# A change to a kernel

A Trainium2 kernel in raw Bass. Each change is traced through the code before it is run; then its result is given, and at the end why.

## The inputs

From the reference program:

~~~python
D_MODEL = 1024
BATCH = 1
SEQ = 512
DEPTH = 2
HEAD_DIM = 64
N_HEADS_MOBA = 8
N_HEADS_DIL = 8
N_HEADS_EVEN = N_HEADS_MOBA + N_HEADS_DIL
EVEN_WIDTH = N_HEADS_EVEN * HEAD_DIM
MOBA_BLOCK = 256
MOBA_TOPK = 3
MOBA_Q_CHUNK = 32
DIL_PAIRS = ((128, 1), (512, 4), (2048, 16))
N_HEADS_DIFF = 8
DIFF_HEAD_DIM = 64
DIFF_WIDTH = N_HEADS_DIFF * 2 * DIFF_HEAD_DIM
DIFF_Q_BLOCK = 128
DIFF_EPS = 1e-5
D_FF = 2816
CONV_WIDTH = 3
ROPE_THETA = 10000.0
NORM_EPS = 1e-6
N_EVEN = (DEPTH + 1) // 2
N_ODD = DEPTH // 2
f32 = jnp.float32
RET_HEADS = 4
RET_QK_DIM = 128
RET_V_DIM = 256
MLSTM_HEADS = 4
MLSTM_QK_DIM = 128
MLSTM_V_DIM = 256
CONV_WIDTH_2 = 4
CHUNK = 128
D_FF_2 = -(-8 * D_MODEL // (3 * 256)) * 256
ROPE_BASE = 10000.0
NORM_EPS_2 = 1e-5
DEEPNORM_ALPHA = (2 * DEPTH) ** 0.25
DEEPNORM_BETA = (8 * DEPTH) ** -0.25
RET_QK = RET_HEADS * RET_QK_DIM
RET_V = RET_HEADS * RET_V_DIM
ML_QK = MLSTM_HEADS * MLSTM_QK_DIM
ML_V = MLSTM_HEADS * MLSTM_V_DIM
def setup_inputs(seed=0):
    out = dict(first_inputs(seed))
    for name, value in second_inputs(seed + 1).items():
        if name != "x":
            out[name + "_2"] = value
    return out
def setup_inputs(seed=0):
    import zlib
    import numpy as np
    out = dict(_drawn_inputs(seed))
    spreads = {}
    factors = {'odd_lambda_q1': 3.726,
     'odd_lambda_k2': 8.0,
     'b_merge_2': 8.0,
     'conv_b_2': 8.0,
     'ret_norm_g_2': 36.179,
     'mlstm_norm_g_2': 34.876}
    for name, (base, spread) in spreads.items():
        noise = np.random.default_rng([zlib.crc32(name.encode()), seed]).standard_normal(out[name].shape)
        drawn = base * np.exp(spread * noise) if base else spread * noise
        out[name] = __import__('jax').numpy.asarray(drawn.astype(out[name].dtype))
    for name, factor in factors.items():
        out[name] = (out[name] * factor).astype(out[name].dtype)
    return out
~~~

## The kernel

This version passes the check below. Parts that the changes do not touch are left out, as marked.

~~~python
import math
from contextlib import ExitStack
import numpy as np
import concourse.bass as bass
from concourse import mybir
from concourse.alu_op_type import AluOpType as ALU
F32 = mybir.dt.float32
F32R = mybir.dt.float32r
BF16 = mybir.dt.bfloat16
ACT = mybir.ActivationFunctionType
AX_X = mybir.AxisListType.X
P = 128
S = 512
D = 1024
DT = D // P
TB = S // P
D_FF = 2816
FT = D_FF // P
# ... lines 19 to 24 left out
LAMBDA_INIT = 0.8 - 0.6 * math.exp(-0.3 * 1)
TRI = [sum((TB - j) * P for j in range(b)) for b in range(TB)]
TRQ = [sum((j + 1) * P for j in range(b)) for b in range(TB)]
TRI_N = TB * (TB + 1) // 2 * P
def columns(sizes):
    at, out = 0, {}
    for name, n in sizes:
        out[name] = (at, n)
        at += n
    return out, at
PARAMS, N_PARAMS = columns(
    [("even_norm", DT), ("odd_norm", DT), ("ffn_norm0", DT), ("ffn_norm1", DT), ("final_norm", DT), ("subln", 1)]
    + [(f"{n}{l}", c) for l in range(2) for n, c in (
        ("fconv_w", 3 * 2 * FT), ("fconv_b", 2 * FT))]
    + [("lambdas", 4 * HD)]
    + [(f"{n}{l}", c) for l in range(2) for n, c in (
        ("w_if", DT * 36), ("b_i", 1), ("b_f", 1), ("b_merge", 2 * DT), ("mconv_w", 4 * DT), ("mconv_b", DT),
# ... lines 42 to 48 stand in the diff
def weight_units():
    out = []
    def fm(name, layer, k, c0, c1):
        for c in range(c0, c1, 256):
            for k0 in range(0, k // P, 4):
                out.append((name, layer, k0, min(4, k // P - k0), c, 256))
    def tm(name, layer, k, c0, c1):
        for c in range(c0, c1, 512):
            for k0 in range(0, k // P, 2):
                out.append((name, layer, k0, 2, c, 512))
# ... lines 59 to 64 left out
    tm("even_w_in", 0, D, 2 * D, 3 * D)
# ... lines 66 to 68 left out
    tm("odd_w_qkv", 0, D, 2 * D, 3 * D)
    fm("odd_w_out", 0, D, 0, D)
    ffn(1)
    for l in range(2):
        rq, rv, rg, mqk, mv, mo, ga, gb = 0, 1024, 2048, 3072, 4096, 5120, 6152, 7176
        fm("w_in_2", l, D, rq, rq + 1024)
        tm("w_in_2", l, D, rv, rv + 1024)
        fm("w_in_2", l, D, mqk, mqk + 1024)
        tm("w_in_2", l, D, mv, mv + 1024)
# ... lines 78 to 94 left out
K = 1024
UNITS = weight_units()
N_UNITS = len(UNITS)
UNIT_AT = np.cumsum([0] + [u[3] * u[5] * P for u in UNITS]).tolist()
class Flows:
    def __init__(self, make):
        self.make, self.sems, self.count, self.at, self.final = make, {}, {}, {}, False
# ... lines 102 to 105 left out
    def restart(self):
        self.count, self.final = {}, True
    def mark(self, flow, *keys, by=1):
        self.count[flow] = self.count.get(flow, 0) + by
        for key in keys:
            self.at[flow, key] = self.count[flow]
        return self.sem(flow), by
    def after(self, flow, key):
        value = self.at.get((flow, key), 0)
        assert value or not self.final, (flow, key)
        return self.sem(flow), value
class Counting:
# ... lines 118 to 124 stand in the diff
        self.engine, self.passed = engine, {}
    def wait_ge(self, sem, value):
        if value > self.passed.get(sem.name, 0):
            self.passed[sem.name] = value
            self.engine.wait_ge(sem, value)
class Memory:
    def __init__(self, nc, banks):
        self.bank = banks
        base = -(-nc.sbuf_base // 64) * 64
        h, big = base + 16 * K, base + 48 * K
        ring = big + 96 * K
        at = lambda name, shape, dt, offset: nc.alloc_sbuf_tensor_at(name, shape, dt, offset=offset)
# ... lines 137 to 142 left out
        self.scr = [at(f"scratch{i}", [P, S], F32, big + 88 * K + 2 * K * i) for i in range(4)]
        small_at = [ring + 44 * K]
        def small(name, cols, dt=F32):
            t = at(name, [P, cols], dt, small_at[0])
            small_at[0] += -(-cols * (2 if dt == BF16 else 4) // 32) * 32
            assert small_at[0] <= nc.sbuf_usable_end
            return t
        self.par = small("params_sb", N_PARAMS)
# ... lines 151 to 162 stand in the diff
            self.q[st] = at(f"q_{st}", [P, DT, S], F32, big)
            self.k[st] = at(f"k_{st}", [P, DT, S], F32, big + 16 * K)
            self.o_hi[st] = at(f"o_hi_{st}", [P, DT, S], F32R, big)
            self.o_lo[st] = at(f"o_lo_{st}", [P, DT, S], F32R, big + 16 * K)
            self.v[st] = at(f"v_{st}", [P, TB, D], F32, big + 32 * K)
            prob_at = [big + kb * K for kb in (48, 53, 58, 63)] + [h, h + 5 * K]
            self.prob[st] = [at(f"prob{i}_{st}", [P, TRI_N], F32, a) for i, a in enumerate(prob_at)]
            self.prob_t[st] = [at(f"probt{i}_{st}", [P, TRI_N], F32, big + (68 + 5 * i) * K) for i in range(4 if st == "e" else 2)]
            self.rope[st] = at(f"rope_{st}", [P, 2 * S], F32, big + 80 * K)
        self.hid_hi = [at(f"hid_hi_{i}", [P, FT, S], F32R, big) for i in range(4)]
        self.hid_lo = [at(f"hid_lo_{i}", [P, FT, S], F32R, big + 44 * K) for i in range(4)]
        two = lambda name, shape, dt, offset: [at(f"{name}{i}", shape, dt, big + offset) for i in range(DEPTH)]
        self.tm = {"r": two("ret_tm", [P, TB, D], F32, 0), "m": two("ml_tm", [P, TB, D], F32, 16 * K)}
# ... lines 176 to 183 left out
        self.sm_m = [two(f"sm_ml{j}_", [P, TRI_N], F32, 48 * K + 512 + 5 * K * j) for j in range(2)]
        self.gates_t = two("gates_t", [P, TRI_N], F32, 58 * K + 512)
        self.row = [two(f"row{j}_", [NH2, S], F32, (80 + 2 * j) * K) for j in range(4)]
        self.select = self.scr[5][0:NH2, :]
        self.z_hi = two("z_hi", [P, DT, S], F32R, 32 * K)
        self.z_lo = two("z_lo", [P, DT, S], F32R, 48 * K)
        self.y_ret = two("y_ret", [P, DT, S], F32, 64 * K)
        self.mix_hi = two("mix_hi", [P, DT, S], F32R, 0)
# ... lines 192 to 199 stand in the diff
table = lambda tables, name: tables[:, TABLES[name][0]:sum(TABLES[name])]
HEAD_BATCHES = {5: (0, 3), 8: (3, 6), 10: (6, 8)}
class Panels:
    def __init__(self, next_unit):
        self.next_unit, self.turn = next_unit, 0
    def fm(self, tiles, k_tiles, tile0=0, beside=None):
        for panel in range(tiles // 2):
            for _ in range(-(-k_tiles // 4)):
# ... lines 208 to 214 left out
    def tm(self, beside):
# ... lines 216 to 223 left out
def attention_steps(st):
    for n in range(1, DT + 3):
# ... lines 226 to 228 left out
        for kb in reversed(range(TB)):
            if n <= DT and kb:
                yield "normalise", n - 1, kb - 1
            if n + 1 < DT:
                yield "scores", n + 1, kb
            if 2 <= n < DT + 2:
                yield "values", n - 2, kb
            if n <= DT:
                yield "transpose", n - 1, kb
            if st == "d" and n >= 3 and kb == 2:
                yield "head_squares", n - 3, None
            if kb:
# ... lines 241 to 246 left out
def pe_program(e, fl, m):
    w = Once(e)
    mark, after, bank = fl.mark, fl.after, m.bank
    freed = [None] * 8
    at = {"unit": 0, "turn": 0}
    def bank_is_free(b):
        if freed[b]:
            w.wait_ge(*after(*freed[b]))
# ... lines 255 to 260 left out
    def gemm_fm(st, tiles, k_tiles, hi, lo, ready, evacuated, tile0=0, beside=None, after_panel=None):
        for panel in range(tiles // 2):
# ... lines 263 to 266 left out
            while kt < k_tiles:
# ... lines 268 to 271 left out
                for k in range(nk):
                    w.wait_ge(*after(ready[0], (ready[2], kt)))
                    w.wait_ge(*after(ready[1], (ready[2], kt)))
                    for step, (wt, a) in enumerate(((wh, hi), (wh, lo), (wl, hi))):
                        for j, b in enumerate(banks):
# ... lines 277 to 281 left out
                mm.then_inc(*mark("gemm", ("unit", u), *[("tile", st, f0 + j) for j in range(2) if kt == k_tiles]))
# ... lines 283 to 285 left out
            for j, b in enumerate(banks):
                freed[b] = evacuated(f0 + j)
            if after_panel and panel == 0:
                after_panel()
    def gemm_tm(st, hi, lo, ready, evacuated, beside):
        for panel in range(2):
            for kt0 in range(0, DT, 2):
# ... lines 293 to 295 left out
                for k in range(2):
# ... lines 297 to 299 left out
                    for pair in ((0, 1), (2, 3)):
                        for step, (a, wt) in enumerate(((hi, wh), (lo, wh), (hi, wl))):
                            for t in pair:
# ... lines 303 to 306 left out
                                if step == 2 and kt == DT - 1:
                                    keys = [("tm", st, panel, t)] + [("unit", u)] * (t == 3)
                                    mm.then_inc(*mark("gemm", *keys))
                                    freed[t] = evacuated(panel, t)
                if kt != DT - 1:
                    mm.then_inc(*mark("gemm", ("unit", u)))
# ... lines 313 to 315 left out
    def keep_clock(n):
        w.wait_ge(*after("masks", 0))
        bank_is_free(SPARE)
        for _ in range(n):
            e.matmul(bank[SPARE][:, :], m.ident_bf, m.causal_t_bf, start=True, stop=True)
    def sum_square(tile, first, last, *keys):
        w.wait_ge(*after("small_in", 2))
        bank_is_free(SUMSQ)
        for tb in range(TB):
            mm = e.matmul(bank[SUMSQ][:, tb:tb + 1], tile[:, tb * P:(tb + 1) * P], m.ones[:, 0:1],
                          start=first and tb == 0, stop=last, skip_group_check=True)
        mm.then_inc(*mark("sumsq", *keys))
    def flush_squares(st):
# ... lines 329 to 333 left out
        freed[SUMSQ] = ("root", st)
# ... lines 335 to 337 left out
        e.matmul(bank[SPREAD][:, :], m.ones[:, :], m.tally[:, :], start=True, stop=True).then_inc(*mark("spread", st))
    def spread_for_products(st):
        spread_diagonal(st)
        freed[SPREAD] = ("r_bc", st)
    def attention(st):
        q, k, v, prob, prob_t = m.q[st], m.k[st], m.v[st], m.prob[st], m.prob_t[st]
        results = 2 if st == "e" else 1
        turn = {"s": 0, "t": 0}
        def scores(g, i, score_banks=(0, 1, 2, 3)):
# ... lines 347 to 368 stand in the diff
                turn["t"] += 1
                slot = (2 * g + c) % len(prob)
                bank_is_free(b)
                for i in range(kb, TB):
                    w.wait_ge(*after("normed", (st, 2 * g + c, i)))
                    t = e.transpose(bank[b][:, (i - kb) * P:(i - kb + 1) * P],
                                    prob[slot][:, TRQ[i] + kb * P:TRQ[i] + (kb + 1) * P], m.ident[:, :])
                t.then_inc(*mark("transposed", (st, g, c, kb)))
                freed[b] = ("probt_act" if (kb + c) % 2 == 0 else "probt_dve", (st, g, c, kb))
        def values(g, kb):
            b, width = 6 + g % 2, P // results
# ... lines 380 to 382 left out
            for c in range(results):
                w.wait_ge(*after("probt_act" if (kb + c) % 2 == 0 else "probt_dve", (st, g, c, kb)))
                o = e.matmul(bank[b][c * width:(c + 1) * width, kb * P:S], v[:, kb, g * P + c * width:g * P + (c + 1) * width],
                             prob_t[(g * results + c) % len(prob_t)][:, TRI[kb]:TRI[kb] + (TB - kb) * P],
                             start=kb == TB - 1, stop=kb == 0, skip_group_check=True)
                if kb == 0:
                    o.then_inc(*mark("values", (st, g, c)))
            if kb == 0:
                freed[b] = ("o_copy", g) if st == "d" else ("o_lo", (st, g))
        def head_squares(n):
# ... lines 393 to 396 left out
            for tb in range(TB):
                mm = e.matmul(bank[b][:, tb:tb + 1], m.scr[4 + n % 2][:, tb * P:(tb + 1) * P], m.ones[:, 0:1],
                              start=tb == 0, stop=True, skip_group_check=True)
            mm.then_inc(*mark("headsq", n))
            freed[b] = ("head_sums", n)
        def finish_heads(f0, f1):
            yield
            for f in range(f0, f1):
# ... lines 405 to 411 left out
                freed[b] = ("head_y", f)
            yield
        def early_scores():
            yield
            for g in range(2):
                for i in reversed(range(TB)):
                    scores(g, i, (4, 5, 6, 7))
# ... lines 419 to 429 left out
        for what, g, i in attention_steps(st):
            if what == "scores":
                scores(g, i)
# ... lines 433 to 454 left out
    for layer, st in enumerate("ed"):
# ... lines 456 to 461 left out
    freed[SPREAD] = ("x_normed", ("r0", DT - 1))
    keep_clock(12)
    def layer_norm(st, last, clock_after):
# ... lines 465 to 473 left out
        for n, (f, flow) in enumerate(((3, "centred_sq"), (0, "sq_pool"), (4, "sq_dve"), (6, "sq_dve"))):
# ... lines 475 to 477 left out
        freed[SUM] = ("centred", (st, DT - 1))
        freed[SUMSQ] = ("root", st)
        keep_clock(9)
        spread_diagonal(st)
        freed[SPREAD] = ("x_normed", (st, DT - 1))
        if clock_after:
            keep_clock(12)
    for layer in range(DEPTH):
        L = str(layer)
        st = "r" + L
        ready = ("h_hi", "h_lo", st)
        def products(kind, h, score_banks, prepare_banks):
            if kind == "m":
                b = prepare_banks[h % 2]
                w.wait_ge(*after("row_max", L))
                w.wait_ge(*after("tables_in", "select" + L))
# ... lines 494 to 506 left out
            for sb in range(TB):
                b, width = score_banks[sb % 2], (TB - sb) * P
                bank_is_free(b)
                e.matmul(bank[b][:, 0:width], k_h[:, sb * P:(sb + 1) * P], q_h[:, sb * P:S],
                         start=True, stop=True).then_inc(*mark("scores", (kind + L, h, sb)))
# ... lines 512 to 514 left out
        def outputs(kind, h):
# ... lines 516 to 524 left out
            for tb in range(TB):
# ... lines 526 to 532 left out
                freed[b] = ("out_row" if kind == "r" else "out_den", (kind + L, h, tb))
# ... lines 534 to 553 left out
        freed[GB] = ("row_z", L)
# ... lines 555 to 564 left out
        freed[6] = ("floor", L)
        gemm_tm("mv" + L, m.h_hi, m.h_lo, ready, lambda panel, t: ("v_act" if t % 2 else "v_dve", ("m" + L, panel, t)), begin("m"))
        finish("m")
        def gated(kind, name):
            late = []
            def transposes():
                for f in late:
# ... lines 572 to 574 left out
                    for i in range(TB):
                        tr = e.transpose(bank[b][:, i * P:(i + 1) * P], m.tm[kind][layer][:, i, f * P:(f + 1) * P], m.ident[:, :])
                    tr.then_inc(*mark("tm_turned", (kind + L, f)))
                    freed[b] = ("z_m", (kind + L, f))
# ... lines 579 to 597 left out
def act_program(e, fl, m, x_in):
    w = Once(e)
    mark, after, bank, scr, stats = fl.mark, fl.after, m.bank, m.scr, m.stats
    at = {"unit": 0, "split": 0}
    def split_unit():
        u = at["split"]
        if u < N_UNITS:
            n = UNITS[u][3] * UNITS[u][5]
            w.wait_ge(*after(f"raw_landed{u % RAW}", u))
            if u >= HL:
                w.wait_ge(*after("gemm", ("unit", u - HL)))
# ... lines 609 to 622 left out
    def root(st, eps, summed):
        w.wait_ge(*after("sumsq", summed))
        e.activation(stats[:, 208:212], bank[SUMSQ][:, 0:TB], ACT.Sqrt, bias=m.eps[:, eps:eps + 1],
                     scale=1.0 / D).then_inc(*mark("root", st))
# ... lines 627 to 629 left out
    def residual(gemm, st, k_tiles, gain, beside=None):
        for tiles in walk.fm(DT, k_tiles, beside=beside):
            if gain:
                for f, _ in tiles:
                    w.wait_ge(*after("x_new", (gemm, f)))
                    e.activation(m.h_hi[:, f, :], m.x[:, f, :], ACT.Copy, scale=m.p(gain, f)).then_inc(*mark("h_hi", (st, f)))
            for f, _ in tiles:
                w.wait_ge(*after("x_new", (gemm, f)))
                square(st, f)
    def attention(st):
        prob, prob_t, v = m.prob[st], m.prob_t[st], m.v[st]
        results = 2 if st == "e" else 1
        def scores(g, i):
# ... lines 643 to 656 stand in the diff
            for c in range(results):
                b = 4 + turn["t"] % 2
                turn["t"] += 1
                if (kb + c) % 2 == 0:
                    w.wait_ge(*after("transposed", (st, g, c, kb)))
                    if g >= 2:
                        w.wait_ge(*after("values", (st, g - 2, c)))
                    if st == "e" and g == 1:
                        w.wait_ge(*after("roped", ("ek", DT - 1)))
                    width = (TB - kb) * P
                    e.activation(prob_t[(g * results + c) % len(prob_t)][:, TRI[kb]:TRI[kb] + width], bank[b][:, 0:width],
                                 ACT.Copy).then_inc(*mark("probt_act", (st, g, c, kb)))
        def values(g):
            b = 6 + g % 2
            w.wait_ge(*after("values", (st, g, results - 1)))
# ... lines 672 to 679 left out
        def finish_heads(f0, f1):
            inv_head = stats[:, 128 + TB * f0:128 + TB * f1]
            w.wait_ge(*after("head_sums", f1 - 1))
            e.activation(inv_head, inv_head, ACT.Sqrt, bias=m.eps[:, 1:2], scale=1.0 / P).then_inc(*mark("head_root", f0))
# ... lines 684 to 690 left out
        def early_scores():
            yield
            for g in range(2):
                for i in reversed(range(TB)):
                    scores(g, i)
# ... lines 696 to 708 left out
        if st == "d":
            w.wait_ge(*after("lam_sums", 0))
            e.activation(stats[:, 202:204], stats[:, 200:202], ACT.Exp).then_inc(*mark("lam_exp", 0))
        score_banks = (4, 5, 6, 7)
        for panel in walk.tm(early_scores()):
            for t in (1, 3):
                w.wait_ge(*after("gemm", ("tm", st + "v", panel, t)))
                e.activation(v[:, t, panel * 512:(panel + 1) * 512], bank[t][:, :], ACT.Copy,
                             scale=stats[:, 208 + t:209 + t]).then_inc(*mark("v_act", (st, panel, t)))
        score_banks = (0, 1, 2, 3)
        finishing = iter(())
        for what, g, i in attention_steps(st):
            if what == "scores":
                scores(g, i)
# ... lines 723 to 739 left out
    def conv_ffn(tag, st):
        def last_tap(f, channels, t):
            e.activation(scr[t][:, :], scr[4 + f % 2][:, :], ACT.Identity, bias=m.p("fconv_b" + tag, channels),
                         scale=m.p("fconv_w" + tag, 2 * 2 * FT + channels)).then_inc(*mark("last_tap", (tag, channels)))
# ... lines 744 to 765 left out
    def ffn(tag):
        for panel in range(FT // 2):
            for tiles in walk.fm(2, DT, 2 * panel):
                for f, b in tiles:
                    w.wait_ge(*after("gemm", ("tile", "g" + tag, f)))
# ... lines 771 to 777 left out
    def layer_norm(st, gain, shift, split):
# ... lines 779 to 783 left out
        for f in range(DT):
            w.wait_ge(*after("x_normed", (st, f)))
            if split:
                e.activation(m.h_hi[:, f, :], scr[f % 4][:, :], ACT.Identity,
                             bias=m.p(shift, f)).then_inc(*mark("h_hi", (st, f)))
            e.activation(m.x[:, f, :], scr[f % 4][:, :], ACT.Identity, bias=m.p(shift, f)).then_inc(*mark("x_shifted", (st, f)))
    def keep_odd(dst, key, panel, width):
        for t in (1, 3):
            w.wait_ge(*after("gemm", ("tm", ("rv" if key == L else "mv") + L, panel, t)))
            for j in range(2):
                c0 = (2 * panel + j) * width
                copy = e.activation(dst[:, t, c0:c0 + DV], bank[t][:, j * DV:(j + 1) * DV], ACT.Copy)
            copy.then_inc(*mark("v_act", (key, panel, t)))
# ... lines 797 to 805 left out
    def gates(h, b):
# ... lines 807 to 810 left out
        for sb in range(TB):
            bias = stats[:, 64 + sb * NH2 + h:65 + sb * NH2 + h]
            c0, width = sb * P, (TB - sb - 1) * P
# ... lines 814 to 823 left out
    def gated(kind, func):
# ... lines 825 to 830 left out
        for panel in range(DT // 2):
            for tiles in walk.fm(2, DT, 2 * panel):
                for f, b in tiles:
                    w.wait_ge(*after("gemm", ("tile", ("rg" if kind == "r" else "mo") + L, f)))
# ... lines 835 to 842 left out
    def merge_gates(kind, panel):
        for tiles in walk.fm(2, DT, 2 * panel):
            for f, b in tiles:
                w.wait_ge(*after("gemm", ("tile", ("ga" if kind == "r" else "gb") + L, f)))
# ... lines 847 to 850 left out
                e.activation(scr[f % 2][:, :], bank[b][:, :], ACT.Sigmoid,
                             bias=m.p("b_merge" + L, (kind == "m") * DT + f)).then_inc(*mark("merge_gate", (kind + L, f)))
    for f in range(DT):
        e.dma_start(m.x[:, f, :], x_in[:, f, :]).then_inc(*mark(f"x_in{f}", 0, by=16))
    w.wait_ge(*after("gains_in", 0))
    for f in range(DT):
# ... lines 857 to 859 left out
        e.activation(m.h_hi[:, f, :], m.x[:, f, :], ACT.Copy, scale=m.p("even_norm", f)).then_inc(*mark("h_hi", ("e", f)))
# ... lines 861 to 864 left out
    for n, st in enumerate("ed"):
# ... lines 866 to 873 left out
    for layer in range(DEPTH):
        L = str(layer)
        for tiles in walk.fm(DT, DT):
            for f, b in tiles:
                w.wait_ge(*after("gemm", ("tile", "qk" + L, f)))
# ... lines 879 to 887 left out
        e.activation(stats[:, 32:48], stats[:, 0:32].rearrange("p (c two) -> p c two", two=2)[:, :, 1], ACT.Sqrt,
                     bias=m.eps[:, 1:2]).then_inc(*mark("head_root", "r" + L))
# ... lines 890 to 894 left out
        e.activation(a_row[R, :], bank[7][R, :], ACT.Identity, bias=bi).then_inc(*mark("row_i", L))
        e.activation(z[R, :], bank[7][32:36, :], ACT.Identity, bias=bf).then_inc(*mark("row_z", L))
        w.wait_ge(*after("row_minus", L))
        e.activation(tmp, tmp, ACT.Exp).then_inc(*mark("row_exp", L))
        w.wait_ge(*after("row_exp", L))
        e.activation(tmp, tmp, ACT.Ln, bias=m.ones[R, 0:1]).then_inc(*mark("row_ln", L))
        for tiles in walk.fm(DT, DT):
            for f, b in tiles:
                w.wait_ge(*after("gemm", ("tile", "mqk" + L, f)))
# ... lines 904 to 906 left out
            for f, _ in tiles:
# ... lines 908 to 910 left out
                e.activation(scr[f % 2][:, :], scr[2 + f % 2][:, :], ACT.Identity, bias=m.p("mconv_b" + L, f),
                             scale=m.p("mconv_w" + L, 3 * DT + f)).then_inc(*mark("mqk_tap3", (L, f)))
# ... lines 913 to 916 left out
        e.activation(stats[:, 80:96].rearrange("p (h t) -> p t h", h=NH2), bank[6][:, 16:32].rearrange("p (t h) -> p t h", t=TB),
                     ACT.Exp).then_inc(*mark("floor", L))
        for panel in walk.tm(early_gates()):
# ... lines 920 to 943 left out
def dve_program(e, fl, m):
    w = Once(e)
    mark, after, bank, scr, stats = fl.mark, fl.after, m.bank, m.scr, m.stats
    at = {"unit": 0, "split": 0}
# ... lines 948 to 961 left out
    def diagonals(st):
        r_col = stats[:, 208:212]
        w.wait_ge(*after("root", st))
        e.reciprocal(r_col, r_col).then_inc(*mark("r_col", st))
# ... lines 966 to 969 left out
    def residual(gemm, st, k_tiles, scale, gain=None, beside=None):
        for tiles in walk.fm(DT, k_tiles, beside=beside):
            for f, b in tiles:
                w.wait_ge(*after("gemm", ("tile", gemm, f)))
                e.scalar_tensor_tensor(m.x[:, f, :], m.x[:, f, :], scale, bank[b][:, :],
                                       ALU.mult, ALU.add).then_inc(*mark("x_new", (gemm, f)))
# ... lines 976 to 982 left out
    def add_swapped():
        for key, f, dst, sin in swapped:
# ... lines 985 to 988 left out
            e.tensor_tensor(dst, dst, sw[:, :], ALU.add).then_inc(*mark("roped", (key, f)))
        swapped.clear()
    def times_cos(key, tiles, dst, rope, copied):
        add_swapped()
        for f, _ in tiles:
            w.wait_ge(*after(copied, (key, f)))
            w.wait_ge(*after("tables_in", ("rope", key[0])))
            e.tensor_tensor(dst(f), scr[f % 2][:, :], rope[:, 0:S], ALU.mult).then_inc(*mark("cos", (key, f)))
            swapped.append((key, f, dst(f), rope[:, S:2 * S]))
    def attention(st):
        q, k, v, prob, prob_t = m.q[st], m.k[st], m.v[st], m.prob[st], m.prob_t[st]
        results = 2 if st == "e" else 1
        def rope(key, dst, scale, beside, first):
            for tiles in walk.fm(DT, DT, beside=beside):
# ... lines 1003 to 1005 left out
                for f, b in tiles:
                    w.wait_ge(*after("gemm", ("tile", key, f)))
                    w.wait_ge(*after("r_bc", st))
                    if f >= 2 or key[1] == "k":
                        before = (key, f - 2) if f >= 2 else (st + "q", DT - 2 + f)
                        w.wait_ge(*after(f"halves_swapped{f % 2}", before))
                        w.wait_ge(*after("cos", before))
                    e.scalar_tensor_tensor(scr[f % 2][:, :], bank[b][:, :], scale, m.r_bc[:, :],
                                           ALU.mult, ALU.mult).then_inc(*mark("rope_t", (key, f)))
                times_cos(key, tiles, lambda f: dst[:, f, :], m.rope[st], "rope_t")
# ... lines 1016 to 1024 stand in the diff
                n = 2 * g + c
                w.wait_ge(*after("exp", (st, n, 0)))
                e.reciprocal(m.col(n, 2, 0, TB), m.col(n, 1, 0, TB)).then_inc(*mark("inv", (st, n)))
            if st == "d":
                w.wait_ge(*after("inv", (st, n)))
                w.wait_ge(*after("lam", 0))
                e.tensor_scalar(m.col(n, 2, 0, TB), m.col(n, 2, 0, TB), stats[:, 205:206], None,
                                ALU.mult).then_inc(*mark("inv", (st, n)))
        def normalise(g, i):
            n = 2 * g
            p0, p1 = (prob[(n + c) % len(prob)][:, TRQ[i]:TRQ[i] + (i + 1) * P] for c in range(2))
            w.wait_ge(*after("inv", (st, n + 1)))
            if st == "e":
                e.tensor_scalar(p0, p0, m.col(n, 2, i), None, ALU.mult).then_inc(*mark("normed", (st, n, i)))
                e.tensor_scalar(p1, p1, m.col(n + 1, 2, i), None, ALU.mult).then_inc(*mark("normed", (st, n + 1, i)))
            else:
                e.tensor_scalar(p1, p1, m.col(n + 1, 2, i), None, ALU.mult).then_inc(*mark("second_map", (st, n, i)))
                w.wait_ge(*after("second_map", (st, n, i)))
                e.scalar_tensor_tensor(p0, p0, m.col(n, 2, i), p1, ALU.mult, ALU.add).then_inc(*mark("normed", (st, n, i)))
        def transpose(g, kb):
            for c in range(results):
                b = 4 + turn["t"] % 2
                turn["t"] += 1
                if (kb + c) % 2:
                    w.wait_ge(*after("transposed", (st, g, c, kb)))
# ... lines 1050 to 1053 left out
                    width = (TB - kb) * P
                    e.tensor_copy(prob_t[(g * results + c) % len(prob_t)][:, TRI[kb]:TRI[kb] + width],
                                  bank[b][:, 0:width]).then_inc(*mark("probt_dve", (st, g, c, kb)))
# ... lines 1057 to 1065 left out
        def finish_heads(f0, f1):
# ... lines 1067 to 1080 left out
            e.reciprocal(inv_head, inv_head).then_inc(*mark("head_inv", f0))
# ... lines 1082 to 1099 left out
        def early_scores():
            add_swapped()
            yield
            for g in range(2):
                for i in reversed(range(TB)):
                    scores(g, i)
                    yield
        def lambdas():
# ... lines 1108 to 1112 left out
            e.tensor_reduce(stats[:, 200:202], scr[4][:, 0:2 * HD].rearrange("p (a b) -> p a b", a=2),
                            AX_X, ALU.add).then_inc(*mark("lam_sums", 0))
# ... lines 1115 to 1118 left out
            e.tensor_scalar(stats[:, 205:206], stats[:, 204:205], -LAMBDA_INIT, None, ALU.add).then_inc(*mark("lam", 0))
# ... lines 1120 to 1129 left out
        for panel in walk.tm(early_scores()):
            for t in (0, 2):
                w.wait_ge(*after("gemm", ("tm", st + "v", panel, t)))
# ... lines 1133 to 1136 left out
        for what, g, i in attention_steps(st):
# ... lines 1138 to 1141 left out
            elif what == "scores":
# ... lines 1143 to 1168 left out
    def scaled(flow, tag, gemm, st, tiles):
        for f, b in tiles:
            w.wait_ge(*after("gemm", ("tile", gemm + tag, f)))
# ... lines 1172 to 1196 left out
    def ffn(tag):
        for panel in range(FT // 2):
            for _ in walk.fm(2, DT, 2 * panel):
                pass
            for tiles in walk.fm(2, DT, 2 * panel):
                for f, b in tiles:
                    w.wait_ge(*after("gemm", ("tile", "v" + tag, f)))
# ... lines 1204 to 1210 left out
    def layer_norm(st, last, gain, shift, split):
        squares = scr + [m.r_bc, m.tally]
        w.wait_ge(*after("x_sum", st))
        for f in range(DT):
            w.wait_ge(*after("x_new", (last, f)))
            e.scalar_tensor_tensor(m.x[:, f, :], bank[SUM][:, :], -1.0 / D, m.x[:, f, :],
                                   ALU.mult, ALU.add).then_inc(*mark("centred", (st, f)))
        for f in (4, 6):
            w.wait_ge(*after("centred_sq", (st, f + 1)))
            e.tensor_tensor(squares[f][:, :], squares[f][:, :], squares[f + 1][:, :], ALU.add).then_inc(*mark("sq_dve", (st, f)))
        diagonals(st)
        w.wait_ge(*after("spread", st))
        for f in range(DT + 1):
# ... lines 1224 to 1230 left out
            if f and split:
                g = f - 1
                w.wait_ge(*after("h_hi", (st, g)))
                e.scalar_tensor_tensor(m.h_lo[:, g, :], scr[g % 4][:, :], m.p(shift, g), f32(m.h_hi[:, g, :]),
                                       ALU.add, ALU.subtract).then_inc(*mark("h_lo", (st, g)))
    def keep_even(dst, key, panel, width):
        for t in (0, 2):
            w.wait_ge(*after("gemm", ("tm", ("rv" if key == L else "mv") + L, panel, t)))
            for j in range(2):
                c0 = (2 * panel + j) * width
                copy = e.tensor_copy(dst[:, t, c0:c0 + DV], bank[t][:, j * DV:(j + 1) * DV])
            copy.then_inc(*mark("v_dve", (key, panel, t)))
    def products(kind, h, score_banks, prepare_banks):
        if kind == "m":
# ... lines 1245 to 1247 left out
            e.tensor_tensor(m.r_bc[:, :], bank[prepare_banks[h % 2]][:, :], m.causal_t_bf, ALU.add).then_inc(*mark("gate_mask", (L, h)))
        yield
        for sb in range(TB):
            width = (TB - sb) * P
            if kind == "r":
                sm, weights_t = m.sm_r[h % 2][layer], m.decay[layer][:, h, 0:width]
                w.wait_ge(*after("tables_in", ("decay", L)))
# ... lines 1255 to 1257 left out
            w.wait_ge(*after("scores", (kind + L, h, sb)))
# ... lines 1259 to 1269 left out
    def finish(kind):
        for h in range(NH2):
            coming = products(kind, h + 2, (0, 1), (2, 3)) if h + 2 < NH2 else iter(())
            next(coming, None)
            for tb in range(TB):
# ... lines 1275 to 1279 left out
                e.bn_stats(six, m.tm[kind][layer][:, tb, h * DV:(h + 1) * DV]).then_inc(*mark("head_six", (kind + L, c)))
                w.wait_ge(*after("head_six", (kind + L, c)))
                e.bn_aggr(stats[:, 2 * c:2 * c + 2], six).then_inc(*mark("head_stats", (kind + L, c)))
            for _ in coming:
                pass
    def normalise_heads(kind):
        w.wait_ge(*after("head_root", kind + L))
        e.reciprocal(stats[:, 32:48], stats[:, 32:48]).then_inc(*mark("head_scale", kind + L))
# ... lines 1288 to 1293 left out
    def gate_rows():
# ... lines 1295 to 1304 left out
        e.tensor_tensor_scan(big_f, lf, z, 0.0, ALU.add, ALU.add).then_inc(*mark("row_sum", L))
# ... lines 1306 to 1314 left out
    def mqk_taps(tiles):
        for back in (1, 2, 3):
            for f, _ in tiles:
                t, u = scr[f % 2], scr[2 + f % 2]
                w.wait_ge(*after(f"mqk_tap{4 - back}", (L, f)))
                e.scalar_tensor_tensor(t[:, back:S], u[:, 0:S - back], m.p("mconv_w" + L, (3 - back) * DT + f), t[:, back:S],
                                       ALU.mult, ALU.add).then_inc(*mark(f"mqk_tap{3 - back}", (L, f)))
# ... lines 1322 to 1343 left out
    def merge_ret(panel):
        for _ in walk.fm(2, DT, 2 * panel):
            pass
        for tiles in walk.fm(2, DT, 2 * panel):
            for f, b in tiles:
                w.wait_ge(*after("gemm", ("tile", "pr" + L, f)))
# ... lines 1350 to 1352 left out
    def merge_mlstm(panel):
        for _ in walk.fm(2, DT, 2 * panel):
            pass
        for tiles in walk.fm(2, DT, 2 * panel):
            for f, b in tiles:
                w.wait_ge(*after("gemm", ("tile", "pm" + L, f)))
# ... lines 1359 to 1363 left out
            for f, _ in tiles:
                t = scr[2 + f % 2]
                w.wait_ge(*after("merged_m", (L, f)))
                e.tensor_tensor(t[:, :], t[:, :], m.y_ret[layer][:, f, :], ALU.add).then_inc(*mark("mix_sum", (L, f)))
# ... lines 1368 to 1379 left out
    e.tensor_copy(m.masks[:, :], m.masks_f32[:, :]).then_inc(*mark("masks", 0))
    for n, st in enumerate("ed"):
# ... lines 1382 to 1396 left out
    for layer in range(DEPTH):
# ... lines 1398 to 1402 left out
        for panel in walk.tm(begin("r")):
# ... lines 1404 to 1413 left out
        for panel in walk.tm(begin("m")):
# ... lines 1415 to 1426 left out
        e.tensor_tensor(stats[:, 32:48], stats[:, 0:32].rearrange("p (c two) -> p c two", two=2)[:, :, 1], wide,
                        ALU.add).then_inc(*mark("m_var", L))
# ... lines 1429 to 1440 left out
def pool_program(e, fl, m, params, tables):
    w = Once(e)
    mark, after, scr = fl.mark, fl.after, m.scr
    gains = PARAMS["subln"][0]
    def tally_squares(st):
        for f in range(1, ON_POOL):
# ... lines 1447 to 1449 left out
            e.tensor_tensor(m.tally[:, :], m.tally[:, :], scr[4 + f % 2][:, :], ALU.add).then_inc(*mark("tally", (st, f)))
    def tally_x(last):
        for f in range(1, ON_POOL):
# ... lines 1453 to 1455 left out
            e.tensor_tensor(m.tally[:, :], m.x[:, 0, :] if f == 1 else m.tally[:, :], m.x[:, f, :],
                            ALU.add).then_inc(*mark("tally", (last, f)))
    def add_squares(st):
        for f in (1, 2):
# ... lines 1460 to 1462 left out
            e.tensor_tensor(scr[0][:, :], scr[0][:, :], scr[f][:, :], ALU.add).then_inc(*mark("sq_pool", (st, "first" if f == 1 else 0)))
    e.dma_start(m.par[:, 0:gains], params[:, 0:gains]).then_inc(*mark("gains_in", 0, by=16))
    e.dma_start(m.par[:, gains:], params[:, gains:]).then_inc(*mark("params_in", 0, by=16))
    e.dma_start(m.ones[:, :], table(tables, "ones")).then_inc(*mark("small_in", 0, by=16))
    e.dma_start(m.ident[:, :], table(tables, "ident")).then_inc(*mark("small_in", 1, by=16))
    e.dma_start(m.eps[:, :], table(tables, "eps")).then_inc(*mark("small_in", 2, by=16))
    for f in range(DT):
        w.wait_ge(*after(f"x_in{f}", 0))
    e.dma_start(m.masks_f32[:, :], table(tables, "masks")).then_inc(*mark("masks_in", 0, by=16))
    tally_squares("e")
    for n, st in enumerate("ed"):
# ... lines 1474 to 1479 stand in the diff
        L = str(layer)
        w.wait_ge(*after("gemm", ("tile", f"dn{1 + layer}", DT - 1)))
        e.dma_start(m.rope2[layer][:, :], table(tables, "rope128")).then_inc(*mark("tables_in", by=16))
        e.dma_start(m.decay[layer][:, :, :], table(tables, "decay")).then_inc(
            *mark("tables_in", ("rope", L), ("decay", L), by=16))
        w.wait_ge(*after("headnorm", ("r" + L, NH2 * TB - 1)))
        e.dma_start(m.select, table(tables, "select")[0:NH2, :]).then_inc(*mark("tables_in", "select" + L, by=16))
        tally_x("wo" + L)
# ... lines 1488 to 1490 left out
def sp_program(e, fl, m, weights, y_out):
    w = Once(e)
    mark, after, scr = fl.mark, fl.after, m.scr
    at = {"unit": 0, "split": 3, "load": 0}
    def load_unit():
        u = at["load"]
        if u < N_UNITS:
# ... lines 1498 to 1501 left out
            e.dma_start(m.raw[u % RAW][:, 0:n], weights[UNIT_AT[u]:UNIT_AT[u + 1]].rearrange(
                "(p c) -> p c", p=P)).then_inc(*mark(f"raw_landed{u % RAW}", u, by=16))
# ... lines 1504 to 1510 left out
    def swap(key, copied, half, before):
        for tiles in walk.fm(DT, DT):
            for f, _ in tiles:
# ... lines 1514 to 1519 left out
                for p0 in range(0, P, half):
# ... lines 1521 to 1523 left out
                    d.then_inc(*mark(f"halves_swapped{i}", *last, by=16))
# ... lines 1525 to 1529 left out
    for st in "ed":
        swap(st + "q", "rope_t", HD // 2, None)
        swap(st + "k", "rope_t", HD // 2, st + "q")
        for _ in walk.tm(iter(())):
# ... lines 1534 to 1537 left out
    for layer in range(DEPTH):
        swap(str(layer), "rope_copy", DK // 2, None)
        for _ in walk.tm(iter(())):
            pass
        through(DT, DT)
        for _ in walk.tm(iter(())):
# ... lines 1544 to 1548 left out
    for f in range(DT):
        w.wait_ge(*after("x_shifted", (f"r{DEPTH}", f)))
        e.dma_start(y_out[:, f, :], m.x[:, f, :]).then_inc(*mark("y_stored", f, by=16))
    w.wait_ge(*after("y_stored", DT - 1))
def build(nc, weights, params, tables, x_in, y_out):
    with ExitStack() as ctx:
# ... lines 1555 to 1562 left out
        def on_pool(e):
            pool_program(e, fl, m, params, tables)
# ... lines 1565 to 1570 left out
            block.sync(on_sp)
            block.scalar(on_act)
            block.vector(on_dve)
            block.gpsimd(on_pool)
            block.tensor(on_pe)
def shape_tables():
    t = np.zeros((P, N_TABLES), np.float32)
    def put(name, a):
        t[:, TABLES[name][0]:sum(TABLES[name])] = a
# ... lines 1580 to 1595 stand in the diff
    pos = np.arange(S, dtype=np.float32)
    def rope(inv, half):
        ang = (pos[None, :] * inv[:, None]).astype(np.float32).astype(np.float64)
        cos, sin = np.cos(ang), np.sin(ang)
        n = P // (2 * half)
        return np.concatenate([np.tile(cos, (2 * n, 1)), np.tile(np.concatenate([-sin, sin]), (n, 1))], 1)
    put("rope64", rope((1.0 / 10000.0 ** (np.arange(32, dtype=np.float32) * 2.0 / 64)).astype(np.float32), 32))
    put("rope128", rope((10000.0 ** (-np.arange(64, dtype=np.float32) / 64)).astype(np.float32), 64))
    rel = np.arange(S)[None, :] - np.arange(P)[:, None]
    lg = np.log(1.0 - 2.0 ** (-5.0 - np.arange(NH2)))
    put("decay", np.concatenate([np.where(rel >= 0, np.exp(g * np.maximum(rel, 0)), 0) for g in lg], 1))
    sel = np.zeros((P, NH2 * P))
    for h in range(NH2):
        sel[h, h * P:(h + 1) * P] = 1
    put("select", sel)
    return t
def kernel(**inputs):
    import concourse.bacc as _bacc
    from concourse.bass_utils import run_bass_kernel_spmd as _run
    a = {k: np.asarray(v) for k, v in inputs.items()}
    pieces = []
    for name, layer, k0, nk, c, w in weight_units():
        m = a[name][layer][k0 * P:(k0 + nk) * P, c:c + w]
        pieces.append(m.reshape(nk, P, w).transpose(1, 0, 2).reshape(-1))
    weights = np.concatenate(pieces)
    params = np.zeros((P, N_PARAMS), np.float32)
    def put(name, v):
        params[:, PARAMS[name][0]:sum(PARAMS[name])] = v
    tiles = lambda v: v.reshape(-1, P).T
    put("even_norm", tiles(a["even_norm"][0]))
    put("odd_norm", tiles(a["odd_norm"][0]))
    put("final_norm", tiles(a["final_norm"]))
    put("subln", tiles(a["odd_subln"][0]))
    put("lambdas", np.concatenate([a["odd_lambda_" + n][0] for n in ("q1", "k1", "q2", "k2")])[None, :])
    for l in range(2):
        L = str(l)
        put("ffn_norm" + L, tiles(a["ffn_norm"][l]))
        put("fconv_w" + L, tiles(a["ffn_conv_w"][l].reshape(-1)))
        put("fconv_b" + L, tiles(a["ffn_conv_b"][l]))
        w_if = np.zeros((D, 36), np.float32)
        w_if[:, 0:4] = a["w_in_2"][l][:, 6144:6148]
        w_if[:, 32:36] = a["w_in_2"][l][:, 6148:6152]
        put("w_if" + L, w_if.reshape(DT, P, 36).transpose(1, 0, 2).reshape(P, -1))
        params[0:4, PARAMS["b_i" + L][0]] = a["b_if_2"][l][0:4]
        params[0:4, PARAMS["b_f" + L][0]] = a["b_if_2"][l][4:8]
        put("b_merge" + L, tiles(a["b_merge_2"][l]))
        put("mconv_w" + L, tiles(a["conv_w_2"][l].reshape(-1)))
        put("mconv_b" + L, tiles(a["conv_b_2"][l]))
        for n, src in (("ret_g", "ret_norm_g_2"), ("ml_g", "mlstm_norm_g_2"), ("ln1_g", "ln1_g_2"), ("ln1_b", "ln1_b_2"),
                       ("ln2_g", "ln2_g_2"), ("ln2_b", "ln2_b_2")):
            put(n + L, tiles(a[src][l]))
    x_fm = np.ascontiguousarray(a["x"][0].T.reshape(DT, P, S).transpose(1, 0, 2))
    arrays = {"weights": weights, "params": params, "tables": shape_tables(), "x_fm": x_fm}
# ... lines 1649 to 1653 left out
    y = np.asarray(r.results[0]["y_fm"])
    return np.ascontiguousarray(y.transpose(2, 1, 0).reshape(1, S, D))
~~~

## The check

Each version is built for the chip and then run in the instruction-level simulator with its race detector on. The run must end, and the outputs must be finite and agree with the reference within bounds. A version can fail by a data race, a semaphore race, a deadlock, NaN or inf, wrong values, a read of memory that it has not written, or a refusal by the build. The simulator fills memory that was never written with NaN and refuses most reads of bytes that still belong to an earlier tile.

## Change 1, to the kernel above

~~~diff
--- before.py
+++ after.py
@@ -42,7 +42,7 @@
         ("ret_g", DT), ("ml_g", DT), ("ln1_g", DT), ("ln1_b", DT), ("ln2_g", DT), ("ln2_b", DT))]
 )
 TABLES, N_TABLES = columns([
-    ("masks", 15 * P),
+    ("masks", 6 * P), ("mask_rows", 2 * S),
     ("ident", P), ("ones", P), ("eps", 2),
     ("rope64", 2 * S), ("rope128", 2 * S), ("decay", NH2 * S), ("select", NH2 * P),
 ])
@@ -118,7 +118,7 @@
     def matmul(self, *a, **k):
         return self
     transpose = activation = tensor_tensor = scalar_tensor_tensor = tensor_scalar = tensor_reduce = matmul
-    tensor_copy = reciprocal = memset = tensor_tensor_scan = bn_stats = bn_aggr = dma_start = matmul
+    tensor_copy = reciprocal = memset = tensor_tensor_scan = tensor_tensor_reduce = bn_stats = bn_aggr = dma_start = matmul
     wait_ge = then_inc = matmul
 class Once:
     def __init__(self, engine):
@@ -151,12 +151,12 @@
         self.ident = small("ident", P)
         self.ones = small("ones", P)
         self.eps = small("eps", 2)
-        self.masks = small("masks_bf16", 15 * P, BF16)
+        self.masks = small("masks_bf16", 6 * P, BF16)
         self.stats = small("stats", 256)
         self.scr += [small(f"scratch{4 + i}", S) for i in range(2)]
         self.r_bc = small("inverse_rms", S)
         self.tally = small("diagonals", S)
-        self.masks_f32 = at("masks_f32", [P, 15 * P], F32, big)
+        self.masks_f32 = at("masks_f32", [P, 6 * P], F32, big)
         self.ident_bf, self.causal_bf, self.causal_t_bf = self.masks[:, 0:P], self.masks[:, P:2 * P], self.masks[:, 2 * P:6 * P]
         self.q, self.k, self.v, self.o_hi, self.o_lo, self.prob, self.prob_t, self.rope = {}, {}, {}, {}, {}, {}, {}, {}
         for st in "ed":
@@ -192,8 +192,8 @@
         self.mix_lo = two("mix_lo", [P, DT, S], F32R, 16 * K)
     def p(self, name, i=0, n=1):
         return self.par[:, PARAMS[name][0] + i:PARAMS[name][0] + i + n]
-    def dil(self, kind, part):
-        return self.masks[:, (6 + 3 * kind + part) * P:(7 + 3 * kind + part) * P]
+    def mask_row(self, g, width):
+        return self.scr[4 + g // (DT // 2)][:, S - width:S]
     def col(self, m, what, i=0, n=1):
         return self.stats[:, 16 * (m % 8) + 4 * what + i:16 * (m % 8) + 4 * what + i + n]
 f32 = lambda ap: ap.bitcast(F32)
@@ -347,22 +347,18 @@
             b = [score_banks[2 * (turn["s"] % 2) + c] for c in range(2)]
             turn["s"] += 1
             width = (i + 1) * P
-            if st == "e" and g >= DT // 2:
-                adds = [(kb, m.dil(min(i - kb, 2), part)) for kb in range(i + 1) for part in range(3)]
-            else:
-                adds = [(i, m.causal_bf)]
             w.wait_ge(*after("masks", 0))
             for c in range(2):
                 bank_is_free(b[c])
-                for j, (kb, mask) in enumerate(adds):
-                    e.matmul(bank[b[c]][:, kb * P:(kb + 1) * P], m.ident_bf, mask, start=j == 0, stop=False, skip_group_check=True)
+                if st == "d":
+                    e.matmul(bank[b[c]][:, i * P:(i + 1) * P], m.ident_bf, m.causal_bf, start=True, stop=False, skip_group_check=True)
             w.wait_ge(*after("roped", (st + "q", g)))
             w.wait_ge(*after("roped", (st + "k", g)))
             for c in range(2):
                 p0 = c * HD
                 e.matmul(bank[b[c]][:, 0:width], q[p0:p0 + HD, g, i * P:(i + 1) * P], k[p0:p0 + HD, g, 0:width],
-                         start=False, stop=True, skip_group_check=True).then_inc(*mark("scores", (st, g, i, c)))
-                freed[b[c]] = ("exp", (st, 2 * g + c, i))
+                         start=st == "e", stop=True, skip_group_check=True).then_inc(*mark("scores", (st, g, i, c)))
+                freed[b[c]] = ("exp" if st == "d" else "neg_max", (st, 2 * g + c, i))
         def transpose(g, kb):
             for c in range(results):
                 b = 4 + turn["t"] % 2
@@ -643,14 +639,19 @@
             width = (i + 1) * P
             for c in range(2):
                 n, b = 2 * g + c, score_banks[2 * (turn["s"] % 2) + c]
+                p = prob[n % len(prob)][:, TRQ[i]:TRQ[i] + width]
                 w.wait_ge(*after("neg_max", (st, n, i)))
+                if st == "e":
+                    e.activation(p, p, ACT.Exp, bias=m.col(n, 0, i), scale=-1.0,
+                                 accum_out=m.col(n, 1, i)).then_inc(*mark("exp", (st, n, i)))
+                    continue
                 if g == 2:
                     w.wait_ge(*after("gemm", ("tm", st + "v", 1, 3)))
-                if g >= 3 and c < results:
+                if g >= 3 and c == 0:
                     w.wait_ge(*after("transposed", (st, g - 3, c, 0)))
-                if g >= 3 and c >= results:
+                if g >= 3 and c == 1:
                     w.wait_ge(*after("normed", (st, 2 * (g - 3), 0)))
-                e.activation(prob[n % len(prob)][:, TRQ[i]:TRQ[i] + width], bank[b][:, 0:width], ACT.Exp, bias=m.col(n, 0, i),
+                e.activation(p, bank[b][:, 0:width], ACT.Exp, bias=m.col(n, 0, i),
                              accum_out=m.col(n, 1, i)).then_inc(*mark("exp", (st, n, i)))
             turn["s"] += 1
         def transpose(g, kb):
@@ -1016,9 +1017,19 @@
         def scores(g, i):
             for c in range(2):
                 n, b = 2 * g + c, score_banks[2 * (turn["s"] % 2) + c]
+                width = (i + 1) * P
                 w.wait_ge(*after("scores", (st, g, i, c)))
-                e.tensor_reduce(m.col(n, 0, i), bank[b][:, 0:(i + 1) * P], AX_X, ALU.max,
-                                negate=True).then_inc(*mark("neg_max", (st, n, i)))
+                if st == "d":
+                    e.tensor_reduce(m.col(n, 0, i), bank[b][:, 0:width], AX_X, ALU.max,
+                                    negate=True).then_inc(*mark("neg_max", (st, n, i)))
+                    continue
+                w.wait_ge(*after("mask_rows_in", 1))
+                if g == 2:
+                    w.wait_ge(*after("gemm", ("tm", st + "v", 1, 3)))
+                if g >= 3:
+                    w.wait_ge(*after("transposed", (st, g - 3, c, 0)))
+                e.tensor_tensor_reduce(prob[n % len(prob)][:, TRQ[i]:TRQ[i] + width], bank[b][:, 0:width], m.mask_row(g, width),
+                                       -1.0, 3e38, ALU.add, ALU.min, m.col(n, 0, i)).then_inc(*mark("neg_max", (st, n, i)))
             turn["s"] += 1
         def inverse(g):
             for c in range(2):
@@ -1474,6 +1485,11 @@
         if n:
             w.wait_ge(*after("gemm", ("tile", "dn0", DT - 1)))
         e.dma_start(m.rope[st][:, :], table(tables, "rope64")).then_inc(*mark("tables_in", ("rope", st), by=16))
+        if st == "e":
+            w.wait_ge(*after("sumsq", ("e", 7)))
+            for i in range(2):
+                rows = table(tables, "mask_rows")[:, i * S:(i + 1) * S]
+                e.dma_start(scr[4 + i][:, :], rows).then_inc(*mark("mask_rows_in", i, by=16))
         tally_squares(f"f{n}")
         tally_squares("r0" if n else "d")
     for layer in range(DEPTH):
@@ -1580,16 +1596,15 @@
     i, j = np.arange(P)[:, None], np.arange(P)[None, :]
     eye = np.eye(P, dtype=np.float32)
     neg = np.float32(-(2.0 ** 99))
-    masks = [eye, np.where(j <= i, 0, neg)] + [np.where(i <= j, 0, neg)] * TB
-    top = lambda a: (a.view(np.uint32) & np.uint32(0xFFFF0000)).view(np.float32)
+    causal = np.where(j <= i, 0, neg)
+    put("masks", np.concatenate([eye, causal] + [np.where(i <= j, 0, neg)] * TB, 1))
+    dilated = []
     for kind in range(3):
         dist = P * kind + i - j
         count = np.where(dist >= 0, (dist <= 128).astype(int) + (dist % 4 == 0) + (dist % 16 == 0), 0)
-        ln = np.where(count > 0, np.log(np.maximum(count, 1)), neg).astype(np.float32)
-        a = top(ln.copy())
-        b = top((ln - a).astype(np.float32))
-        masks += [a, b, (ln - a - b).astype(np.float32)]
-    put("masks", np.concatenate(masks, 1))
+        dilated.append(np.where(count > 0, np.log(np.maximum(count, 1)), neg).astype(np.float32))
+    none = np.zeros((P, P), np.float32)
+    put("mask_rows", np.concatenate([none, none, none, causal, dilated[2], dilated[2], dilated[1], dilated[0]], 1))
     put("ident", eye)
     put("ones", 1.0)
     put("eps", np.array([[1e-6, 1e-5]]))
~~~

### Trace

1. The diff, hunk by hunk.
- TABLES: "masks" goes from 15·P to 6·P columns, and "mask_rows" of 2·S = 1024 columns is new.
- Counting: gains the name `tensor_tensor_reduce`.
- Memory: `masks` and `masks_f32` shrink to 6·P. `dil` goes and `mask_row(g, width)` arrives, a view of `scr[4]` or `scr[5]`.
- PE scores: stage "e" loses its mask matmuls, its product takes `start=True`, and the bank is freed by "neg_max".
- ACT scores: "e" runs Exp in place on `prob`, scale -1, with no slot waits. "d" tests c instead of `results`.
- DVE scores: "e" writes `prob` and `col(n, 0, i)` by a fused add and min.
- Pool: two DMAs into `scr[4]`, `scr[5]`, flow "mask_rows_in".
- Tables: the masks are rebuilt.

2. Shapes. `masks` is eye, causal and four transposed causal blocks, 6 blocks of 128, matching `put("masks", ...)` and `masks_f32`. `causal_t_bf` is columns 2P:6P, the last printed reader of `masks`, so nothing printed reaches past 6P. "mask_rows" concatenates 8 blocks, 1024 = 2·S. SBUF only shrinks.

3. Are the mask contents right? `mask_row` takes `[:, S - width:S]` of `scr[4 + g // 4]`.
- g=0, i=0: width 128, the causal block.
- g=3, i=2: width 384, none, none, causal. The old code masked only block i for g<4, so they agree.
- g=4, i=3: dilated[2], dilated[2], dilated[1], dilated[0]. The old index min(i-kb, 2) for kb=0..3 gives 2, 2, 1, 0.
- g=7, i=1: dilated[1], dilated[0], again equal.

The three-part bf16 split summed to the same fp32 value that is now stored whole.

4. Arithmetic of the new pair. `tensor_tensor_reduce(..., -1.0, 3e38, ALU.add, ALU.min, col)`, read as out = -(s+m) and col = min over out starting at 3e38, gives col = -max(s+m). Exp with scale -1 and bias col gives exp(s+m-max). A masked entry is about +6.3e29, finite and below 3e38; negated, it exponentiates to 0. The diagonal is always allowed (count 3 at distance 0), so no row is wholly masked. The builder's argument order is not printed, and the Trainium skill does not say it; this stays a risk.

5. Is the operand mix legal? in0 is PSUM fp32, in1 is SBUF, and out and accumulator are SBUF fp32. The Trainium skill's PSUM page allows a VectorE instruction one PSUM tensor input, and there is exactly one. No pair of SBUF tensor inputs exists to start in different quadrants. The Exp input moves from PSUM to SBUF, which ACT may read.

6. PSUM without the mask matmul. For "e" each bank receives one matmul with `start=True, stop=True` over `0:width`, at most 512 fp32 columns, so nothing accumulates on stale bits. Does DVE still read when PE returns? `bank_is_free(b[c])` still runs for both c, now on ("neg_max", (st, 2g+c, i)). ACT no longer reads that bank: its branch reads `p` and then continues. DVE is the sole reader and its completion frees the bank. When transposes and values take banks 4-7 after the early scores, the stored key is neg_max as well.

7. The removed "exp" link: did it protect anything besides PSUM? It made PE, and through it DVE, wait for ACT.
- `col(n, 0, i)` repeats every 8 maps, so g=4 rewrites the bias columns of g=0. DVE `inverse` waits `("exp", (st, n, 0))`; i runs 3,2,1,0, so i=0 is ACT's last for that map. `normalise` further waits on inv. DVE's scores(4) also waits transposed of g=1, later than g=0's normalisation. The old bias reads are finished.
- `col(n, 1, i)`: ACT writes it for g=4 only after DVE's neg_max of g=4, behind DVE's own inverse of g=0.

8. Slots of `prob` in "e": six, index n % 6.
- g=0 and 1 use slots 0..3 at big+48K..68K, clear of q, k and v (0..48K) and of `masks_f32` (3 KiB at big).
- g=2 uses slots 4 and 5, at h, over h_hi. DVE waits `("gemm", ("tm", "ev", 1, 3))`, issued on the last panel's last matmul, after PE's h reads.
- g=3, c=1: n=7, slot 1, last used by n=1. DVE waits transposed (0, 1, 0). kb runs downward, so kb=0 is the last transpose of that map, and it follows exp and normalise.
- g=7, c=0: n=14, slot 2, last used by n=8, g=4; the wait names g-3=4.

ACT's in-place Exp follows neg_max of its own tile, so it inherits all of these.

9. Could the DVE wait on transposed close a cycle? In `attention_steps`, step n issues scores(n+1) and transpose(n-1). scores(n+1) needs transposed of g=n-2, issued at step n-1. Those transposes need normalised maps and banks freed by probt copies, all placed in step n-1 or before on DVE and ACT. For n=2, g=3 needs g=0 from step 1. The first two heads need none. No cycle appears.

10. The mask DMAs. Pool waits `("sumsq", ("e", 7))`, then loads both rows. The squares of x use `scr[4 + f % 2]`: f=6 in `scr[4]`, f=7 in `scr[5]`. TensorE matmuls complete in program order, as the Trainium skill's tensor page states, so the f=7 increment covers earlier PE reads; Pool's tally reads lie ahead on Pool itself. Does key ("e", 7) exist? The call that marks it stands in left-out lines; `after` would assert in the final pass if not. The helper `sum_square(..., *keys)` and `tally_squares(st)` keyed by (st, f) suit it, but this is not shown.

11. Completion of the two DMAs. Both add 16 to one semaphore; `after("mask_rows_in", 1)` is 32, the full total, so no partial mixture can satisfy it. Every DVE score of "e" passes that wait before reading. Pool blocks on nothing later than the sums of the input squares, so the load cannot wait on the attention scores.

12. Who overwrites `scr[4]` and `scr[5]` during "e"? Next squares: ACT's `residual` waits `("x_new", (gemm, f))` first, which DVE issues after its attention scores. `head_squares` is yielded only for "d". The `lam_sums` reduction reads `scr[4]`; its wait on ACT is under `st == "d"`, and its writing lines are left out. The rope buffer `sw` is left out too. `scr[f % 2]` is the product buffer and four large scratches exist, so 2 and 3 are natural, but unprinted.

13. Stage "d". PE keeps the causal matmul, `start=st == "e"` is False, and freed stays "exp". With results=1, `c == 0` equals `c < results` and `c == 1` equals `c >= results`. Nothing moves.

14. Weighing. No fault followed from the printed lines. The riskiest new access is DVE's write into a reused `prob` slot, closed by `w.wait_ge(*after("transposed", (st, g - 3, c, 0)))`; next come the resident mask rows, closed by the 32-count wait and x_new. Residual doubt lies in the argument order of the fused instruction and the unseen ("e", 7) mark, either of which would surface as a build refusal or wrong values. The forecast is a pass.

Verdict before the run: it passes the check (chance of passing: 79 in 100).

### Result

The version passed the check. It also gave the right result on a Trainium2 chip.

## Why change 1 passed

A near version failed with a semaphore race:

~~~text
SemaphoreRace: DVE (I-5474) waits for semaphore $151 tables_in >= 16, which can be met by Pool (I-10150) (incremented it to 16) and also by Pool (I-10153) (incremented it to 48): on hardware the wait may pass after either.
~~~

From that version to this one:

~~~diff
--- before.py
+++ after.py
@@ -1024,5 +1024,5 @@
                                     negate=True).then_inc(*mark("neg_max", (st, n, i)))
                     continue
-                w.wait_ge(*after("tables_in", "mask_rows"))
+                w.wait_ge(*after("mask_rows_in", 1))
                 if g == 2:
                     w.wait_ge(*after("gemm", ("tm", st + "v", 1, 3)))
@@ -1490,5 +1490,5 @@
             for i in range(2):
                 rows = table(tables, "mask_rows")[:, i * S:(i + 1) * S]
-                e.dma_start(scr[4 + i][:, :], rows).then_inc(*mark("tables_in", "mask_rows", by=16))
+                e.dma_start(scr[4 + i][:, :], rows).then_inc(*mark("mask_rows_in", i, by=16))
         tally_squares(f"f{n}")
         tally_squares("r0" if n else "d")
~~~

The easiest place to break was the semaphore carrying the two new Pool DMAs. In the near version they incremented `tables_in`, which already carried the rope table: the first rope DMA brings it to 16 and the mask rows to 32 and 48.

The message says a DVE wait for `tables_in` >= 16 can be met by Pool (I-10150), which brought it to 16, or by Pool (I-10153), which brought it to 48. That wait is likely `w.wait_ge(*after("tables_in", ("rope", key[0])))` in `times_cos`, and I-10153 likely the second mask row. Pool waits for `("sumsq", ("e", 7))` before the mask rows, never for the rope DMA to land.

The rule is in the Trainium skill's DMA page and in the message: when DMAs in flight share a semaphore, a later one's increments can fill an earlier wait's count.

Here `mark("mask_rows_in", i, by=16)` gives the rows their own flow. Both still share it, but `after("mask_rows_in", 1)` is 32, the full total, so only both completions satisfy it. `tables_in` again has rope "e" alone until rope "d", which first waits for `("tile", "dn0", DT - 1)`. The near version on a chip: not run.

The trace in hindsight. Step 11 came nearest: it checked that the new wait asks for the full 32. That alone did not decide it, since the near version's wait for the rows also asked for the full total, 48. What decided it the trace did not state: the separate flow keeps the rope wait on `tables_in` at 16 unambiguous, and the near version failed there.

Step 10 rested on a left-out `("e", 7)` mark; the build and the pass show that it exists. It also closed Pool's own tally reads by their place on Pool, which is issue order, not completion; the pass shows no race there in the simulator. Step 4 guessed the argument order of `tensor_tensor_reduce`; the right result settles it. Step 8's place of `h_hi` and step 12's `sw` and lambda writers stand in left-out lines.

To carry over. When a new DMA is added to a kernel whose waits count a shared semaphore, check every existing wait on that semaphore as well as the new one: each needs either the full total of what can be in flight or proof that the later DMA starts after the earlier wait has passed or after the increments that this wait counts have arrived.
